# A change to a kernel

A Trainium2 kernel in Tile. Each change is traced through the code before it is run; then its result is given, and at the end why.

## The inputs

From the reference program:

~~~python
D_MODEL = 2048
BATCH = 1
SEQ = 256
DEPTH = 1
S5_WIDTH = D_MODEL // 2
S5_GROUP = 16
S5_GROUPS = S5_WIDTH // S5_GROUP
S5_STATE = 64
S5_DT_MIN = 0.001
S5_DT_MAX = 0.1
DN_HEADS = 8
DN_DK = 128
DN_DV = 128
DN_QK_WIDTH = DN_HEADS * DN_DK
DN_V_WIDTH = DN_HEADS * DN_DV
DN_CONV = 4
DN_CHUNK = 64
DN_DT_MIN = 0.001
DN_DT_MAX = 0.1
FFN_DIM = 5632
FFN_CONV = 3
NORM_EPS = 1e-6
OFF_U = S5_WIDTH
OFF_QKV = OFF_U + 2 * DN_QK_WIDTH + DN_V_WIDTH
OFF_Z = OFF_QKV + DN_V_WIDTH
OFF_BETA = OFF_Z + DN_HEADS
OFF_ALPHA = OFF_BETA + DN_HEADS
OFF_GS = OFF_ALPHA + D_MODEL
N_IN = OFF_GS + D_MODEL
SPLITS = [OFF_U, OFF_QKV, OFF_Z, OFF_BETA, OFF_ALPHA, OFF_GS]
GRID_W = 64
CTX_LEN = 256
D_MIX = D_MODEL
D_ATTN = D_MIX // 2
D_RWKV = D_MIX - D_ATTN
HEAD_DIM = 64
N_HEADS_A = D_ATTN // HEAD_DIM
N_KV_HEADS = 4
GQA_GROUP = N_HEADS_A // N_KV_HEADS
WINDOW = 128
BLOCK = 128
BAND = BLOCK + 2 * WINDOW
ROPE_BASE = 10000.0
RWKV_HEAD = 64
N_HEADS_R = D_RWKV // RWKV_HEAD
def setup_inputs(seed=0):
    out = dict(first_inputs(seed))
    for name, value in second_inputs(seed + 1).items():
        if name != "x":
            out[name + "_2"] = value
    return out
def setup_inputs(seed=0):
    import zlib
    import numpy as np
    out = dict(_drawn_inputs(seed))
    spreads = {}
    factors = {'mix_norm_w': 4.271,
     's5_log_dt': 38.352,
     's5_a_re': 64.0,
     's5_a_im': 38.128,
     's5_b_re': 52.584,
     's5_b_im': 54.912,
     's5_c_re': 53.32,
     's5_c_im': 53.736,
     'dn_norm_w': 8.0,
     'ffn_norm_w': 3.855,
     'final_norm_w': 2.742,
     'ada_b_2': 2.781,
     'norm1_g_2': 5.249,
     'norm2_g_2': 26.113,
     'attn_sink_2': 8.0,
     'w_up_2': 13.557,
     'k_k_2': 200.0,
     'k_a_2': 5.173,
     'lnx_g_2': 172.43,
     'lnx_b_2': 200.0,
     'w0_2': 3.664}
    for name, (base, spread) in spreads.items():
        noise = np.random.default_rng([zlib.crc32(name.encode()), seed]).standard_normal(out[name].shape)
        drawn = base * np.exp(spread * noise) if base else spread * noise
        out[name] = jnp.asarray(drawn.astype(out[name].dtype))
    for name, factor in factors.items():
        out[name] = (out[name] * factor).astype(out[name].dtype)
    return out
~~~

## The kernel

This version passes the check below. Parts that the changes do not touch are left out, as marked.

~~~python
import itertools
from contextlib import ExitStack
import numpy as np
import concourse.bass as bass
import concourse.tile as tile
from concourse import mybir
from concourse._compat import with_exitstack
F32 = mybir.dt.float32
F32R = mybir.dt.float32r
BF16 = mybir.dt.bfloat16
AF = mybir.ActivationFunctionType
ALU = mybir.AluOpType
AX = mybir.AxisListType
PSUM = bass.MemoryType.PSUM
# ... lines 15 to 42 left out
def _constants():
# ... lines 44 to 63 left out
    return np.concatenate([c[n].astype(np.float32) for n, _ in _CS], axis=1)
class Feat:
    def __init__(self, tiles):
        self.tiles = tiles
# ... lines 68 to 71 left out
class Kern:
# ... lines 73 to 83 left out
    def feat(self, n, name, dt=F32):
        return Feat([self.t4([128, 4, 256], dt, name=f"{name}{i}") for i in range(n // 4)])
# ... lines 86 to 91 left out
    def t4(self, shape, dt=F32, name="t4"):
        return self.pb.tile(shape, dt, tag="b4", name=name, bufs=self.N4)
# ... lines 94 to 103 left out
    def pm(self, shape, name="pm"):
        return self.ps.tile(shape, F32, tag="m", name=name, bufs=4)
# ... lines 106 to 115 left out
    def setup(self):
# ... lines 117 to 121 left out
        one = self.pc.tile([128, 1], F32, name="one")
# ... lines 123 to 125 left out
        for nm, v in (("e6", EPS), ("e12", EPS * EPS), ("e6x128", 128 * EPS), ("lnx", 64e-5), ("hpi", float(np.pi / 2))):
            t = self.pc.tile([128, 1], F32, name="eps_" + nm)
            nc.vector.memset(t, v)
            self.eps[nm] = t
# ... lines 130 to 132 left out
        nc.scalar.activation(th, cc, AF.Tanh, scale=0.5)
# ... lines 134 to 221 left out
        per = 1 if w % 128 else 2
# ... lines 223 to 255 left out
    def sumsq(self, x, scale=None, nk=16):
        nc = self.nc
        ps = self.pm([128, 256], name="ss")
        for kt in range(nk):
            sq = self.t1([128, 256], name="sq")
            if scale is None:
                nc.scalar.activation(sq, x(kt), AF.Square)
            else:
                nc.scalar.activation(sq, x(kt), AF.Square, scale=scale(kt))
# ... lines 265 to 272 left out
    def rsqrt(self, ps, scale, bias, name="rs", out=None):
        nc = self.nc
        s = self.t1([128, 256], name="sqrt")
        nc.scalar.activation(s, ps, AF.Sqrt, scale=scale, bias=bias)
# ... lines 277 to 279 left out
    def h_alloc(self, nm, n=16):
        return self.feat(n, nm + "h", F32R), self.feat(n, nm + "l", F32R)
# ... lines 282 to 291 left out
    def qkv(self):
        nc = self.nc
        self.KQ = [self.t4([128, 2, 2, 256], name=f"KQ{i}") for i in range(4)]
# ... lines 295 to 297 left out
        def evac_at(blk):
            def evac(i, ps):
                j0 = blk * 4 + i * 2
                t = self.te([128, 2, 256], name="conv")
                for j in range(2):
                    jj = j0 + j
                    nc.scalar.activation(t[:, j], ps[:, j], AF.Copy, scale=cw[:, 72 + jj:73 + jj])
# ... lines 305 to 309 left out
                nc.scalar.activation(th, t, AF.Tanh)
# ... lines 311 to 322 left out
    def inv_norms(self, sqs, N, kind, bias, scale=1.0, floor=None, s=None, ps=None):
# ... lines 324 to 326 left out
        rows = slice(0, 32 * min(n, 4))
# ... lines 328 to 339 left out
        else:
            nc.scalar.activation(s[rows], src[rows], AF.Sqrt, scale=scale, bias=bias if bias == 0.0 else bias[rows])
# ... lines 342 to 350 left out
    def l2(self, half):
# ... lines 352 to 359 left out
        def root(s, src):
            nc.scalar.activation(s[:, :256], src[:, :256], AF.Sqrt, bias=self.eps["e6"])
            nc.scalar.activation(s[:, 256:], src[:, 256:], AF.Sqrt, scale=128.0, bias=self.eps["e6x128"])
# ... lines 363 to 367 left out
    def beta_alpha(self):
        nc = self.nc
        slab, used = self.t4([128, 1024], name="dn_small"), [0]
# ... lines 371 to 389 left out
        nc.scalar.activation(th, BA[:, :, 0:8], AF.Tanh, scale=0.5)
# ... lines 391 to 397 left out
        nc.scalar.activation(e, ab, AF.Exp, scale=-1.0)
# ... lines 399 to 430 left out
    def decay(self):
# ... lines 432 to 441 left out
        for i in range(2):
# ... lines 443 to 445 left out
            s8 = slice(i * 8, i * 8 + 8)
# ... lines 447 to 460 left out
        for h in range(2):
# ... lines 462 to 469 left out
            qe = self.t4([128, 4, 256], name="qe")
# ... lines 471 to 475 left out
    def inv(self, N):
# ... lines 477 to 488 left out
        R = self.t1([128, 16, 16], name="invR")
# ... lines 490 to 511 left out
        for X, Z, nm in ((R.rearrange("p s t -> p t s"), L2, "invDT"), (R, tmp, "invD")):
            Z = Z if nm == "invDT" else tmp.rearrange("p (t b s) -> p t b s", t=16, b=2)
            nc.scalar.activation(Z[:, :, 0], X, AF.Copy, scale=b2[:, 0:1])
            v.tensor_scalar(Z[:, :, 1], X, b2[:, 1:2], None, ALU.mult)
            d = self.t2([128, 16, 32], name=nm)
# ... lines 517 to 520 left out
    def merge(self, N, dT, dN, alloc=None):
# ... lines 522 to 524 left out
        q32 = [slice(32 * q, 32 * q + 32) for q in range(4)]
# ... lines 526 to 562 left out
    def deltanet(self):
# ... lines 564 to 569 left out
        for j in range(4):
            ps = self.pm([128, 4, 128], name="dn_sc")
            for c in range(4):
                cs = slice(c * 64, c * 64 + 64)
# ... lines 574 to 577 left out
            sj = slice(j * 4, j * 4 + 4)
# ... lines 579 to 583 left out
        for j in range(4):
            sj = slice(j * 4, j * 4 + 4)
# ... lines 586 to 595 left out
        S = self.tq([128, 8, 128], name="dn_S")
        oT = [self.tq([128, 4, 256], name=f"dn_o{i}") for i in range(2)]
        for c in range(4):
            cs = slice(c * 64, c * 64 + 64)
# ... lines 600 to 613 left out
            po = [self.pm([128, 4, 64], name="dn_po") for _ in range(2)] if c else [None, None]
# ... lines 615 to 620 left out
            for j in range(4):
                for e in range(2):
                    h = slice(64 * e, 64 * e + 64)
# ... lines 624 to 626 left out
            if c < 3:
                for e in range(2):
                    h = slice(64 * e, 64 * e + 64)
# ... lines 630 to 640 left out
            for e in range(2):
                h = slice(64 * e, 64 * e + 64)
# ... lines 643 to 648 left out
    def z_gate(self):
        nc = self.nc
        self.zT = self.feat(8, "dn_z")
        def evac_at(blk):
            def evac(i, ps):
                th = self.te([128, 2, 256], name="zth")
                nc.scalar.activation(th, ps, AF.Tanh, scale=0.5)
# ... lines 656 to 711 left out
        two = ki.bitcast(F32)
# ... lines 713 to 718 left out
    def s5_setup(self):
# ... lines 720 to 744 left out
        nc.scalar.activation(sh, red, AF.Sin, scale=0.5)
        nc.scalar.activation(ab, red, AF.Abs)
        nc.scalar.activation(ch, ab, AF.Sin, scale=-0.5, bias=self.eps["hpi"])
# ... lines 748 to 782 left out
        ph, pl = t("ph"), t("pl")
        v.tensor_scalar(ph, phi, 384.0, None, ALU.add)
        v.tensor_scalar(ph, ph, 384.0, None, ALU.subtract)
        v.tensor_tensor(pl, phi, ph, ALU.subtract)
# ... lines 787 to 790 left out
        for w, mul in ((0, 16.0), (1, 1.0)):
# ... lines 792 to 796 left out
            v.scalar_tensor_tensor(r, io, mul, bt(pl), ALU.mult, ALU.mult)
            v.tensor_tensor(f, f, r, ALU.add)
    def s5(self):
# ... lines 800 to 805 left out
        for i8 in range(8):
# ... lines 807 to 809 left out
            for q0 in (0, 2):
# ... lines 811 to 819 left out
                nc.scalar.activation(ts_, ts_, AF.Sin, scale=PI2)
                nc.scalar.activation(tc_, tc_, AF.Sin, scale=-PI2, bias=self.eps["hpi"])
                rows = [slice(32 * (q0 + e), 32 * (q0 + e) + 32) for e in range(2)]
                pws = [self.pm([128, 2, 256], name="s5_pw") for _ in range(2)]
# ... lines 824 to 855 left out
    def dn_proj(self):
        nc = self.nc
        self.mdn = self.feat(16, "mdn")
        for blk in range(4):
            ths = []
            def ev_g(i, ps):
                th = self.te([128, 2, 256], name="gdth")
                nc.scalar.activation(th, ps, AF.Tanh, scale=0.5)
# ... lines 864 to 870 left out
    def gs_gate(self):
        nc = self.nc
        self.gs = self.feat(16, "gs")
        for blk in range(4):
            def ev(i, ps, blk=blk):
                j = blk * 4 + i * 2
                nc.scalar.activation(self.gs.pair(j), ps, AF.Tanh, scale=0.5)
            self.dense(self.a["w_in"], 16, 5136 + blk * 512, 512, self.hh, self.hl, ev)
    def glu(self):
# ... lines 880 to 882 left out
        for blk in range(4):
            ths = []
            def ev_b(i, ps):
                th = self.te([128, 2, 256], name="glth")
                nc.scalar.activation(th, ps, AF.Tanh, scale=0.5)
                ths.append(th)
            def ev_a(i, ps, blk=blk):
# ... lines 890 to 894 left out
                for k in range(2):
                    nc.scalar.activation(mh(j + k), t[:, k], AF.Copy, scale=0.5)
# ... lines 897 to 925 left out
    def ffn(self, up_blocks, down, acc, acc_last=None, before_last=None):
        nsl = FF // 512
        cur = None
        for s in range(nsl + 1):
            val, nxt = up_blocks(s) if s < nsl else None, None
            if val is not None and (cur is None or s == nsl - 1):
                nxt = tuple(self.t4([128, 4, 256], F32R, name=f"hid{i}") for i in range(2))
# ... lines 933 to 935 left out
            if cur is not None:
                ph, pl = cur
                for blk in range(4):
# ... lines 939 to 944 left out
                    self.dense(down, 4, blk * 512, 512, lambda k: ph[:, k], lambda k: pl[:, k], ev, r0=(s - 1) * 4)
            if val is not None and nxt is None:
                nxt = tuple(self.t4([128, 4, 256], F32R, name=f"hid{i}") for i in range(2))
# ... lines 948 to 951 left out
    def ffn1(self):
# ... lines 953 to 958 left out
        def up(s):
            acts = []
            def conv(i, ps, base):
                t = self.te([128, 2, 256], name="fconv")
                for j in range(2):
                    jj = base + s * 4 + i * 2 + j
                    w = lambda k: cw[:, k * 88 + jj:k * 88 + jj + 1]
                    nc.scalar.activation(t[:, j], ps[:, j], AF.Copy, scale=w(2))
# ... lines 967 to 970 left out
            def ev_a(i, ps):
                t = conv(i, ps, 0)
                h = self.te([128, 2, 256], name="fth")
                nc.scalar.activation(h, t, AF.Tanh)
# ... lines 975 to 982 left out
                                             lambda i, ps: ev_v(i, ps, th, tl))
        def acc(s, j, ps):
            d = self.x1.pair(j)
            v.tensor_tensor(d, d, ps, ALU.add)
        self.ffn(up, self.a["ffn_down"], acc)
    def mid_norms(self):
        nc = self.nc
        v = nc.vector
        x = self.x1
        fw = self.P("final_norm_w")
        ss = self.pm([128, 2, 256], name="ss")
        for kt in range(16):
            sq = self.t1([128, 256], name="sq")
            nc.scalar.activation(sq, x(kt), AF.Square)
            g = kt % 4
            o = ss[32 * g:32 * g + 32]
            nc.tensor.matmul(o[:, 0], lhsT=self.w2e[:, kt:kt + 1].to_broadcast([128, 32]), rhs=sq, start=kt < 4,
                             stop=False)
            nc.tensor.matmul(o[:, 1], lhsT=self.ones[:, 0:32], rhs=sq, start=False, stop=kt >= 12)
        r = []
        for i in range(2):
            part = self.t1([128, 256], name="sspart")
            nc.scalar.copy(part, ss[:, i])
            tot = self.pm([128, 256], name="sstot")
            nc.tensor.matmul(tot, lhsT=self.ones, rhs=part, start=True, stop=True)
            if i == 0:
                r = self.rsqrt(tot, 1.0 / (32 * D), self.eps["e12"])
            else:
                self.s1 = part
                nc.scalar.copy(part, tot)
        hh, hl = self.h_alloc("h")
        self.norm_split(x, lambda kt: self.gfw[:, kt:kt + 1], lambda kt: self.mod[:, 0, kt:kt + 1], r, hh, hl)
        self.hh, self.hl = hh, hl
    def x2_spill(self):
        nc = self.nc
        x = self.x1
        fw = self.P("final_norm_w")
        r = self.rsqrt(self.s1, 1.0 / (32 * D), self.eps["e6"])
        self.x2d = self.pd.tile([D, T], F32, name="x2d")
        xd = self.x2d.rearrange("(k p) t -> p k t", p=128)
        for i, t in enumerate(x.tiles):
            for k in range(4):
                kt = i * 4 + k
                nc.vector.scalar_tensor_tensor(x(kt), x(kt), fw[:, kt:kt + 1], r, ALU.mult, ALU.mult)
            nc.sync.dma_start(xd[:, i * 4:i * 4 + 4], t)
    def mod1(self):
        self.gs1 = self.tiny([128, 2, 16], name="gs1")
        for w in range(2):
            self.nc.vector.scalar_tensor_tensor(self.gs1[:, w], self.mod[:, w, 16:32], 1.0, self.P("norm1_g"), ALU.add,
                                                ALU.mult)
        fw = self.P("final_norm_w")
        self.gfw, self.w2e = self.tiny([128, 16], name="gfw"), self.tiny([128, 16], name="w2e")
        self.nc.vector.tensor_tensor(self.gfw, self.gs1[:, 0], fw, ALU.mult)
        self.nc.vector.tensor_tensor(self.w2e, fw, fw, ALU.mult)
        self.nc.vector.tensor_scalar(self.w2e, self.w2e, EPS, None, ALU.add)
    def ctx_norm(self):
        nc = self.nc
        x = self.feat_load(16, "ctx_in", self.a["ctxT"])
        return self.norm_x(x, lambda kt: self.gs1[:, 1, kt:kt + 1],
                           lambda kt: self.mod[:, 1, kt:kt + 1])
    def rw_setup(self):
        nc = self.nc
        v = nc.vector
        mp, mn = self.P("ts_prev"), self.P("ts_next")
        self.tsc = self.tiny([128, 32], name="ts_c0")[:, :29]
        v.scalar_tensor_tensor(self.tsc, mp, -1.0, mn, ALU.mult, ALU.subtract)
        v.tensor_scalar(self.tsc, self.tsc, 1.0, None, ALU.add)
        self.w0h = self.tiny([128, 16], name="w0h")
        self.a0h = self.tiny([128, 16], name="a0h")
        v.tensor_scalar(self.w0h, self.P("w0"), 0.5, None, ALU.mult)
        v.tensor_scalar(self.a0h, self.P("a0"), 0.5, None, ALU.mult)
        self.ka = self.tiny([128, 2, 8], name="ka")
        v.tensor_scalar(self.ka[:, 0], self.P("k_a"), 0.5, None, ALU.mult)
        v.tensor_scalar(self.ka[:, 1], self.P("k_a"), -0.5, 1.0, ALU.mult, ALU.add)
    def shift(self, dst, ps, j, m=128):
        nc = self.nc
        op, on = PV["ts_prev"][0] + j, PV["ts_next"][0] + j
        nc.scalar.activation(dst, ps, AF.Copy, scale=self.tsc[:m, j:j + 1])
        nc.vector.scalar_tensor_tensor(dst[:, 1:], ps[:, :255], self.pv[:m, op:op + 1], dst[:, 1:], ALU.mult, ALU.add)
        nc.vector.scalar_tensor_tensor(dst[:, :255], ps[:, 1:], self.pv[:m, on:on + 1], dst[:, :255], ALU.mult,
# ... lines 1063 to 1078 stand in the diff
        for ch, c0, j0 in (("k", 2560, 8), ("v", 3584, 16), ("r", 1536, 0)):
            if ch in what:
                if half == 0:
                    R[ch] = Feat([])
                R[ch].tiles.append(self.t4([128, 4, 256], name=f"{nm}{ch}{half}"))
                def ev(i, ps, t=R[ch], j0=j0):
                    for j in range(2):
                        f = half * 4 + i * 2 + j
                        self.shift(t(f), ps[:, j], j0 + f)
                self.dense(self.a["w_in2"], 16, c0 + half * 512, 512, h[0], h[1], ev)
        if "k" in what:
            self.rw_kk(R, half)
    def rw_gate(self, R, h):
        nc = self.nc
        g = self.t2([128, 2, 256], name="rw_g")
        def ev(i, ps):
            m = (128, 32)[i]
            self.shift(g[:m, i], ps[:m, 0], 26 + i, m)
            nc.scalar.activation(g[:m, i], g[:m, i], AF.Tanh, scale=0.5)
            nc.vector.tensor_scalar(g[:m, i], g[:m, i], 0.5, 0.5, ALU.mult, ALU.add)
        self.dense(self.a["w_in2"], 16, 4864, 160, h[0], h[1], ev)
        R["g"] = g
    def rw_kk(self, R, half):
        nc = self.nc
        def sq(j):
            def f():
                t = self.t1([128, 256], name="sq")
                nc.scalar.activation(t, R["k"](j), AF.Square, scale=self.P("k_k", j))
                return t
            return f
        s = self.pb.tile([128, 256], F32, tag="nsq", name="rw_nsq", bufs=2)
        R["kkn"][half] = self.inv_norms([sq(half * 4 + j) for j in range(4)], 256, "64", 0.0, floor=1e-12, s=s)
    def rw_front(self, R, hp, up, na, el, N, al):
        nc = self.nc
        v = nc.vector
        f5 = float(np.exp(-0.5))
        c3 = lambda ap: ap.rearrange("p (c t) -> p c t", c=4)
        d8 = lambda ap: ap.rearrange("p d (c t) -> p (d c) t", c=4)
        hs = (slice(0, 64), slice(64, 128))
        cols = slice(hp % 2 * 128, hp % 2 * 128 + 128)
        k_, lo = R["k"](hp), R["lo"]
        rev = lambda ap, d: ap if d == 0 else ap[:, ::-1]
        pk = self.pm([128, 256], name="rw_pk")
        R["kkn"][hp // 4](hp % 4, pk)
        kk = self.t1([128, 256], name="rw_kk")
        v.scalar_tensor_tensor(kk, k_, self.P("k_k", hp), pk, ALU.mult, ALU.mult)
# ... lines 1125 to 1132 stand in the diff
        v.tensor_scalar(th, th, 0.5, 0.5, ALU.mult, ALU.add)
        cum = self.t2([128, 2, 256], name="rw_cum")
        for d in range(2):
            v.tensor_tensor_scan(cum[:, d], self.C("reset"), th[:, d], 0.0, ALU.mult, ALU.add)
        E = th
        nc.scalar.activation(E, cum, AF.Exp, scale=-f5)
        Ei = cum
        nc.scalar.activation(Ei, cum, AF.Exp, scale=f5)
        v.tensor_copy(el[:, hp % 2], E.rearrange("p d (c t) -> p d c t", c=4)[:, :, :, 63])
        kd = self.t2([128, 2, 256], name="rw_kd")
        v.tensor_scalar(kd, ta, self.ka[:, 0, hp:hp + 1], self.ka[:, 1, hp:hp + 1], ALU.mult, ALU.add)
        v.tensor_scalar(ta, ta, 0.5, 0.5, ALU.mult, ALU.add)
        for d in range(2):
            v.tensor_tensor(kd[:, d], kd[:, d], rev(k_, d), ALU.mult)
            v.tensor_tensor(ta[:, d], ta[:, d], rev(kk, d), ALU.mult)
        BK = al("BK")([128, 8, 2, 64], name="rw_BK")
        for e, h in enumerate(hs):
            v.scalar_tensor_tensor(BK[h, :, e], d8(Ei[h]), -1.0, d8(ta[h]), ALU.mult, ALU.mult)
            v.tensor_tensor(BK[h, :, 1 - e], d8(kd[h]), d8(Ei[h]), ALU.mult)
        bk = lambda d, c: BK[:, d * 4 + c].rearrange("p a t -> p (a t)")
        AR = (al("AR") if na == 2 else self.t2)([128, 2, na, 256], name="rw_AR")
        for d in range(2):
            a3, k3, e3 = c3(AR[:, d, 0]), c3(rev(kk, d)), c3(E[:, d])
            v.tensor_tensor(a3[:, :, 1:], k3[:, :, 1:], e3[:, :, :63], ALU.mult)
            nc.scalar.copy(a3[:, :, 0:1], k3[:, :, 0:1])
            if na == 2:
                v.tensor_tensor(AR[:, d, 1], rev(R["r"](hp), d), E[:, d], ALU.mult)
        bon = None
        if na == 2:
            bon = self.t1([128, 256], name="rw_bon")
            v.tensor_tensor(bon, kd[:, 0], kd[:, 1, ::-1], ALU.add)
            v.scalar_tensor_tensor(bon, bon, self.P("r_k", hp), R["r"](hp), ALU.mult, ALU.mult)
        yield
        M1 = al("M")([128, 2, 2, 4, 64], name="rw_M1") if na == 2 else None
        mask = [self.C("mrwkv")[:, a * 64:a * 64 + 64].unsqueeze(1).to_broadcast([128, 4, 64]) for a in range(na)]
        BKT = al("BKT")([128, 2, 4, 128], name="rw_BKT")
        for d in range(2):
            pss = [self.pm([128, 4, na, 64], name="rw_ps") for _ in range(2)]
            for c in range(4):
                cs = slice(c * 64, c * 64 + 64)
                for e in range(2):
                    nc.tensor.matmul(pss[e][:, c], lhsT=bk(d, c)[hs[e]], rhs=AR[hs[e], d, :, cs], start=True, stop=True)
            for e in range(2):
                for a in range(na):
                    v.tensor_tensor(M1[:, e, d] if a else N[e][:, hp % 2, d], pss[e][:, :, a], mask[a], ALU.mult)
            pt = self.pm([128, 4, 128], name="rw_pt")
            for c in range(4):
                nc.tensor.transpose(pt[:, c], bk(d, c), self.C("ident"))
            nc.scalar.copy(BKT[:, d], pt)
        yield AR, M1, BKT, bon
    def rw_quad(self, R, hq, S, first, out, b4=()):
        nc = self.nc
        v = nc.vector
        h0, h1 = slice(0, 64), slice(64, 128)
        hs = (h0, h1)
        na = 2 if out else 1
        al = lambda n: self.t4 if n in b4 else self.tq
        up = []
        for n in ("w_up", "a_up"):
            t = self.pb.tile([128, 256], F32, tag=n, name=n, bufs=1)
            nc.sync.dma_start(t, self.a[n][:, hq * 256:hq * 256 + 256])
            up.append(t)
        el = self.tiny([128, 2, 2, 4], name="rw_el", bufs=3)
        N = [al("N")([128, 2, 2, 4, 64], name=f"rw_N{e}") for e in range(2)]
        fr = [self.rw_front(R, 2 * hq + i, up, na, el, N, al) for i in range(2)]
        for f in fr:
            next(f)
        yield
        fr = [next(f) for f in fr]
        yield
        ARs, Ms, BKTs, bons = zip(*fr)
        Nu = [n.rearrange("p a d c t -> p (a d c) t") for n in N]
        dT, dN = self.inv(lambda h: Nu[h][hs[h]])
        SAV = [al("SAV")([128, 2, 2, 2, 2, 64], name=f"rw_SAV{i}") for i in range(2)]
        vp = R["v"].pair(2 * hq)
        vr = self.t2([128, 2, 256], name="rw_vr")
        nc.scalar.copy(vr, vp[:, :, ::-1])
        idn = self.C("ident")
        for i in range(2):
            pv = self.pm([128, 2, 2, 2, 64], name="rw_pv")
            for p in range(2):
                for d in range(2):
                    nc.tensor.transpose(pv[:, p, d].rearrange("t e f -> t (e f)"), (vp, vr)[d][:, p, i * 128:i * 128 + 128],
                                        idn)
            for c in range(2):
                for e in range(2):
                    nc.scalar.copy(SAV[i][hs[1 - e], c, :, :, e], pv[hs[c], :, :, e])
        sav = lambda c, p, d, e, r=slice(0, 128): SAV[c // 2][r, c % 2, p, d, e]
# ... lines 1221 to 1226 left out
        for p in range(2):
            p2 = self.pm([128, 2, 4, 64], name="rw_p2")
            for d in range(2):
                for c in range(4):
                    for e in range(2):
                        o = hs[1 - e]
                        nc.tensor.matmul(p2[hs[e], d, c], lhsT=N[e][o, p, d, c], rhs=sav(c, p, d, e, o), start=True,
# ... lines 1234 to 1239 left out
        for c in range(4):
# ... lines 1241 to 1243 left out
            cs = slice(c * 64, c * 64 + 64)
            if zero:
                X = P2[:, :, :, 0]
            else:
                px = self.pm([128, 2, 2, 64], name="rw_px")
                for p, d, e in pde:
                    nc.tensor.matmul(px[hs[e], p, d], lhsT=ARs[p][hs[e], d, 0, cs], rhs=S[hs[e], p, d], start=True,
# ... lines 1251 to 1253 left out
            if out:
                py = self.pm([128, 2, 2, 64], name="rw_py")
                for p, d, e in pde:
                    nc.tensor.matmul(py[hs[e], p, d], lhsT=S[hs[e], p, d], rhs=ARs[p][hs[e], d, 1, cs],
                                     start=p == d == 0, stop=False)
            pa = self.pm([128, 2, 2, 64], name="rw_pa")
            for p, d, e in pde:
                nc.tensor.matmul(pa[hs[e], p, d], lhsT=DT[hs[e], p * 8 + d * 4 + c], rhs=X[hs[e], p, d], start=True,
# ... lines 1262 to 1264 left out
            if not out or c < 3:
                pS = self.pm([128, 2, 2, 64], name="rw_pS")
                for p, d, e in pde:
                    nc.tensor.matmul(pS[hs[e], p, d], lhsT=BKTs[p][:, d, c, e * 64:e * 64 + 64], rhs=sav(c, p, d, e),
# ... lines 1269 to 1275 left out
            if out:
                for p, d, e in pde:
                    nc.tensor.matmul(py[hs[e], p, d], lhsT=sav(c, p, d, e), rhs=Ms[p][:, e, d, c], start=False,
# ... lines 1279 to 1295 left out
    def ctx_path(self):
        h = self.ctx_norm()
        self.Sst = self.t4([128, 8, 2, 64], name="rw_S")
# ... lines 1299 to 1306 left out
    def early(self, qs):
        next(qs[0])
        for q, n in zip(qs, qs[1:] + [None]):
            for _ in range(2):
# ... lines 1311 to 1314 left out
    def run(self, g):
        for _ in g:
            pass
    def pipeline(self, qs):
        for i, q in enumerate(qs):
            for _ in range(4):
# ... lines 1321 to 1323 left out
        for _ in qs[-1]:
# ... lines 1325 to 1337 left out
    def rw_out_gate(self):
        nc = self.nc
        g = self.rwR["g"]
        gu = [self.t4([128, 1024], name=f"g_up{i}") for i in range(2)]
# ... lines 1342 to 1344 left out
        for j in range(0, 8, 2):
            pg = self.pacc(name="rw_pg")
            for i in range(2):
                cols = slice((j + i) * 128, (j + i) * 128 + 128)
                nc.tensor.matmul(pg[:, i], lhsT=gu[0][:, cols], rhs=g[:, 0], start=i == 0, stop=False)
                nc.tensor.matmul(pg[:, i], lhsT=gu[1][:32, cols], rhs=g[:32, 1], start=False, stop=i == 1)
# ... lines 1351 to 1377 left out
    def attn_cols(self):
        nc = self.nc
        v = nc.vector
        rp = self.t4([128, 1024], name="rope")
# ... lines 1382 to 1388 left out
        def rope(dst, ps, scale):
            raw = self.te([128, 2, 256], name="rope_raw")
            nc.scalar.activation(raw, ps, AF.Copy, scale=scale)
# ... lines 1392 to 1410 left out
        self.kd = [self.t4([128, 2, 2, 256], name=f"kd{f}") for f in range(2)]
        self.vt = self.t4([128, 4, 4, 64], name="vt")
# ... lines 1413 to 1415 left out
        for s, (k, vv) in enumerate(((kv[0], kv[1]), (ck, cv))):
            for f in range(2):
                hf = slice(64 * f, 64 * f + 64)
                for o in (slice(0, 64), slice(64, 128)):
# ... lines 1420 to 1425 left out
    def attention(self):
# ... lines 1427 to 1432 left out
        hf = (slice(0, 64), slice(64, 128))
        idn = self.C("ident")
        for kvh in range(4):
            k2 = self.kd[kvh % 2][:, kvh // 2]
            KS = self.t4([128, 2, 2, 256], F32R, name="at_ks")
            self.split(KS[:, 0], KS[:, 1], k2)
            q2 = self.qT.pair(kvh * 2)
            QS = self.t4([128, 2, 2, 256], F32R, name="at_qs")
# ... lines 1441 to 1444 left out
            for qb in range(2):
                pob = self.ps.tile([128, 2, 256], F32, tag="ada", name="at_po", bufs=1)
                po, rb = (pob[:, i].rearrange("p (f t) -> p f t", f=2) for i in range(2))
                qs = slice(qb * 128, qb * 128 + 128)
                i0 = (kvh * 2 + qb) * 4
                m0 = 128 - 128 * qb
                for f in range(2):
                    j = kvh * 2 + f
                    ps = [self.pacc(name="at_ps").rearrange("p a t -> p (a t)") for _ in range(2)]
# ... lines 1454 to 1479 left out
                i4 = slice(i0, i0 + 4)
# ... lines 1481 to 1510 left out
    def ffn2(self):
# ... lines 1512 to 1517 left out
        def up(s):
            acts = []
            def ev_a(i, ps):
                h = self.te([128, 2, 256], name="fth")
                nc.scalar.activation(h, ps, AF.Tanh, scale=0.5)
# ... lines 1523 to 1545 left out
        self.ffn(up, self.a["w2"], acc, acc_last, before_last)
# ... lines 1547 to 1647 left out
def _layout(inputs):
    g = lambda n: np.asarray(inputs[n])
    cols = []
    for n, w in _PV:
        if n in _PV_REPLICATED:
            cols.append(_replicated(g(_PV_REPLICATED[n])))
        elif n == "s5_log_dt":
            cols.append(_feature_major(np.repeat(g(n).reshape(-1), 64), w))
        else:
            cols.append(_feature_major(g(_PV_FROM.get(n, n)), w))
    a = {"pv": np.concatenate(cols, axis=1), "cst": _constants(), "rope": _rope()}
# ... lines 1659 to 1683 left out
~~~

## The check

Each version is built for the chip and then run in the instruction-level simulator with its race detector on. The run must end, and the outputs must be finite and agree with the reference within bounds. A version can fail by a data race, a semaphore race, a deadlock, NaN or inf, wrong values, a read of memory that it has not written, or a refusal by the build. The simulator fills memory that was never written with NaN and refuses most reads of bytes that still belong to an earlier tile. Tile gives a tile its slot at its first write; tiles of one tag take their slots in the order in which the code first writes them, while other ready work may be reordered; a deadlock over slots is found when the kernel is built.

## Change 1, to the kernel above

~~~diff
--- before.py
+++ after.py
@@ -1063,16 +1063,12 @@
                                        ALU.add)
     def rw_lora(self, R, h, nm):
         nc = self.nc
-        lo = self.t4([128, 2, 2, 256], name=nm + "lora")
-        nc.gpsimd.memset(lo[0:64, :, 1], 0.0)
-        nc.gpsimd.memset(lo[64:128, :, 0], 0.0)
+        lo = self.t4([128, 2, 256], name=nm + "lora")
         def ev(i, ps):
             for l in range(2):
                 t = self.t1([128, 256], name="lo_raw")
                 self.shift(t, ps[:, l], 24 + l)
-                for d in range(2):
-                    hd = slice(64 * d, 64 * d + 64)
-                    nc.scalar.activation(lo[hd, l, d], t[hd], AF.Copy if l else AF.Tanh)
+                nc.scalar.activation(lo[:, l], t, AF.Copy if l else AF.Tanh)
         self.dense(self.a["w_in2"], 16, 4608, 256, h[0], h[1], ev)
         R["lo"] = lo
     def rw_cols(self, R, h, what, nm, half):
@@ -1125,8 +1121,8 @@
         th, ta = self.t2([128, 2, 256], name="rw_th"), self.t2([128, 2, 256], name="rw_ta")
         for x, l, bias in ((th, 0, self.w0h), (ta, 1, self.a0h)):
             pl = self.pm([128, 2, 256], name="rw_pl")
-            nc.tensor.matmul(pl.rearrange("p d t -> p (d t)"), lhsT=up[l][:, cols],
-                             rhs=lo[:, l].rearrange("p d t -> p (d t)"), start=True, stop=True)
+            for d in range(2):
+                nc.tensor.matmul(pl[:, d], lhsT=up[l][hs[d], cols], rhs=lo[hs[d], l], start=True, stop=True)
             for d in range(2):
                 nc.scalar.activation(rev(x[:, d], d), pl[:, d], AF.Tanh, scale=0.5,
                                      bias=bias[:, d * 8 + hp:d * 8 + hp + 1])
~~~

### Trace

1. Hunks.
- Hunk 1, `rw_lora`: `lo` (tag `b4`) goes from [128, 2, 2, 256] to [128, 2, 256]. Both `nc.gpsimd.memset` lines go. The two half-partition activations per `l` become one over `lo[:, l]`.
- Hunk 2, `rw_front`: one matmul with K=128, N=512 into `pl` (tag `m`, bufs=4) becomes two matmuls with K=64, N=256, on `up[l][hs[d], cols]` and `lo[hs[d], l]`, into `pl[:, d]`.

2. Size of `lo`. Before: 2·2·256·4 = 4096 bytes per partition. After: 2·256·4 = 2048 bytes. Other `b4` tiles such as [128, 4, 256] fp32 take 4096 bytes, so the slot size does not change. The number of `t4` calls is the same.

3. Is every byte of `lo` written before it is read? `ev` loops `l` = 0, 1. `shift` begins with `nc.scalar.activation(dst, ps, AF.Copy, scale=self.tsc[:m, j:j + 1])` with m=128, which fills all of `t`. Then `nc.scalar.activation(lo[:, l], t, ...)` fills 128 × 256. The reads `lo[hs[d], l]` cover rows 0–63 and 64–127 of those bytes. There is no zero half left, so the memsets have nothing to supply.

4. What goes with the memsets? They were the first write of `lo`, so they fixed when it took its `b4` slot. The slot is now taken later, at the ScalarE activation inside `ev`. In the printed lines no other `t4` tile is written between the old and the new point. The body of `dense` is left out. The orderings from GpSimd to the matmul also go, and nothing needs them any more.

5. Values. Old: `pl[:, d] = up[l][:, cols].T @ lo_old[:, l, d]`, where `lo_old[:, l, d]` holds `f(t)` on rows 64d..64d+63 and zero elsewhere. That equals `up[l][hs[d], cols].T @ f(t)[hs[d]]`, which is the new matmul. For hp=0, `cols` = 0:128. For hp=1 it is 128:256. For hp=7, 7 % 2 = 1 gives 128:256, inside `up`'s [128, 256]. The function is the same: Tanh for l=0, Copy for l=1.

6. Operand legality. `lhsT` is [64, 128] and `rhs` is [64, 256], both fp32 in SBUF with the same start partition, 0 for d=0 and 64 for d=1. The output is [128, 256] from partition 0, within 512 columns. The Trainium skill, TensorE page, allows tile rows at 0/32/64/96 taken from the operands' start partition, so both forms are legal.

7. Written bits. `pl` is 2·256·4 = 2048 bytes, exactly one bank. `pl[:, 0]` is bytes 0–1023 and `pl[:, 1]` is bytes 1024–2047. Does the second `start=True` damage the first result? It clears bits across the bank, not data. Each matmul is a group of its own with `start=True, stop=True`, so nothing accumulates later, and the d=0 data stays readable.

8. Neighbours on TensorE. With l=0, d=0 runs on row tile 0 and writes partitions 0–127 of the bank. d=1 follows directly on row tile 64 and writes partitions 0–127 of the same bank, so all four quadrants are shared. l=1 repeats this in a new `pl`. Is anything between the two? The loop holds only the matmul. The two outputs are disjoint columns, and both only read their inputs, so no data dependency joins them. The activations on `pl[:, d]` come after both in the code. Tile gives two TensorE instructions queue order only, which does not cover writes from different row tiles into one bank. The Trainium skill, PSUM page, states that different row tiles cannot access one bank at the same time, that software must synchronise them, and that such writes into one bank × quadrant raised the collision error from 4 fp32 columns up. These write 256.

9. Do other row-tiled matmuls differ from this case? The scores use `pss = [self.pm(...) for _ in range(2)]`, one tile per `e`, so each row tile has its own bank. `px[hs[e], p, d]` and `p2[hs[e], d, c]` share a bank but write partitions 0–63 or 64–127 according to `e`, which are disjoint quadrants. The new pair has neither a separate bank nor separate quadrants.

10. Remaining places. The ScalarE reads of `pl[:, d]` against the TensorE writes are a two-engine pair on one tile, which Tile serialises by bank. The `pm` call count is unchanged, so pressure on the four `m` slots is the same. Other readers of `R["lo"]` do not appear in the printed lines.

11. Weighing. Space, coverage, values and legality close in steps 2 to 7. The open fault is step 8: two unsynchronised row-tile writes into one bank and the same quadrants, on every `rw_front` call, first at l=0 of the first call. The build should accept the operands, and the run is expected to stop on a PSUM bank conflict.

Verdict before the run: it fails with a data race (chance of passing: 10 in 100).

### Result

The version failed with a data race.

~~~text
PsumBankConflict: PSUM bank conflict (core 0): PE WRITE(rw_pl_11523) and the earlier PE WRITE(rw_pl_11523) both use PSUM bank 2, partitions 0-31, and nothing orders them: the earlier instruction is PE instruction #7311 and engine PE is only synchronized with PE instructions through #7308. PSUM collision: two Tensor Engine matmuls from different row tiles (stationary operands at SBUF partitions 0 and 64, tiling mode 64x128) write the same PSUM bank quadrant (partitions 0-127 and 0-127) without ordering. The PE array runs different row tiles of one tiling mode concurrently; on trn2 this is NRT error 1004 (PSUM_COLLISION) at 4 or more fp32 columns per matmul and silently wrong sums at 1-2 columns.
Prior Instruction I-11524 :  PE Matmult wait:S[DMAHW4_49]>=576 out=[dt.float32@rw_pl_11523_set:[[512, 128], [1, 256]]] in=[dt.float32@clora_9884_set:[[512, 64], [1, 256]], dt.float32@w_up_11510_set:[[256, 64], [1, 128]]] start_tensor_calc=True stop_tensor_calc=True tile_size=(64, 128) tile_position=(0, 0) 
Current Instruction I-11525 :  PE Matmult out=[dt.float32@rw_pl_11523_set+256:[[512, 128], [1, 256]]] in=[dt.float32@clora_9884_set+32768:[[512, 64], [1, 256]], dt.float32@w_up_11510_set+16384:[[256, 64], [1, 128]]] start_tensor_calc=True stop_tensor_calc=True tile_size=(64, 128) tile_position=(64, 0)  update:S[PE_49]+=3
~~~

## Trying a fix

Step 8 found it: I-11524 (row tile 0) and I-11525 (row tile 64) are its d=0 and d=1 writes into `rw_pl_11523`, bank 2; PE was synchronised only through #7308, not #7311. Each `d` needs its own PSUM tile, as `pss` has; no other printed place repeats the slip.

~~~diff
--- before.py
+++ after.py
@@ -1121,9 +1121,8 @@
         th, ta = self.t2([128, 2, 256], name="rw_th"), self.t2([128, 2, 256], name="rw_ta")
         for x, l, bias in ((th, 0, self.w0h), (ta, 1, self.a0h)):
-            pl = self.pm([128, 2, 256], name="rw_pl")
             for d in range(2):
-                nc.tensor.matmul(pl[:, d], lhsT=up[l][hs[d], cols], rhs=lo[hs[d], l], start=True, stop=True)
-            for d in range(2):
-                nc.scalar.activation(rev(x[:, d], d), pl[:, d], AF.Tanh, scale=0.5,
+                pl = self.pm([128, 256], name="rw_pl")
+                nc.tensor.matmul(pl, lhsT=up[l][hs[d], cols], rhs=lo[hs[d], l], start=True, stop=True)
+                nc.scalar.activation(rev(x[:, d], d), pl, AF.Tanh, scale=0.5,
                                      bias=bias[:, d * 8 + hp:d * 8 + hp + 1])
         v.tensor_scalar(th, th, 0.5, 0.5, ALU.mult, ALU.add)
~~~

Two live `pl` tiles never share a bank, and a reused slot waits for the activation that read it, so the two row tiles no longer meet. Each `rw_front` now writes four `rw_pl` tiles instead of two from the four `m` slots. Each is released after one activation that needs no later `m` tile, so a slot deadlock is unlikely. The remaining risk is a fault from the later first write of `lo`, hidden until now. Chance of passing: 91 in 100.

The patched version passed the check.

The patch cures the fault: with a tile for each `d`, the two row tiles no longer share a bank. The smaller `lo` without memsets and the K=64 matmuls stay; only the shared `pl` of the second hunk is given up. No wait between the two matmuls was added. It gives up `m` space: each call of `rw_front` writes four half-used `rw_pl` tiles, where two full ones served. The run confirms that the slots suffice and that the later first write of `lo` brings no fault; the patched version was not run on a chip.

## Why change 1 failed

The deciding rule is in the Trainium skill, PSUM page: different row tiles must not write one bank × quadrant at once, and software must order them. The kernel before the change issued one K=128 matmul over the zero-padded `lo`, so there was a single row tile. A chip would be harmed too (not run): the page measured error 1004 from 4 fp32 columns per matmul, and these write 256.

The trace in hindsight. Step 8 decided it, and step 9 named the form that a repair could take. The results bear out step 6, since the build accepted the operands. The patched version keeps the `rw_lora` edit and the K=64 operands, which bears out steps 3 and 5 in the simulator. Step 4 rested on the left-out body of `dense`, and step 10 on left-out lines for other readers of `R["lo"]`. The "first call" of step 11 fits the name `clora_9884`, likely the context path.

To carry over. When one matmul is split along K into matmuls that run on different row tiles, such as K=64 operands that start at partitions 0 and 64, check the bank and the output partitions of each: if both write any common quadrant of one PSUM bank, disjoint columns do not separate them. Row tiles of one tiling mode then need separate PSUM banks, outputs in disjoint quadrants, or a wait or an explicit drain between the two.
